# A change to a kernel

A Trainium2 kernel in Tile. Each change is traced through the code before it is run; then its result is given, and at the end why.

## The inputs

From the reference program:

~~~python
D_MODEL = 1024
BATCH = 1
SEQ = 1024
DEPTH = 1
CHUNK = 64
N_LEFT_CHUNKS = 8
HEAD_DIM = 64
N_HEADS_A = 8
N_HEADS_B = 8
WIDTH_A = N_HEADS_A * HEAD_DIM
WIDTH_B = N_HEADS_B * HEAD_DIM
MIX_WIDTH = WIDTH_A + WIDTH_B
MAX_REL = 128
Q_BLOCK = 128
D_FF = 2816
CONV_WIDTH = 3
EPS = 1e-6
NEG_INF = -1e30
kernel_name = "hybrid_chunked_stickbreaking_convffn"
_drawn_inputs = setup_inputs
def setup_inputs(seed: int = 0) -> dict:
    key = jax.random.key(seed)
    ks = jax.random.split(key, 16)
    f32 = jnp.float32
    x = jax.random.normal(ks[0], (BATCH, SEQ, D_MODEL), f32)
    norm1_g = 1.0 + 0.02 * jax.random.normal(ks[1], (DEPTH, D_MODEL), f32)
    w_in = jax.random.normal(ks[2], (DEPTH, D_MODEL, 3 * MIX_WIDTH), f32) * D_MODEL ** -0.5
    rel_bias = 0.1 * jax.random.normal(ks[3], (DEPTH, N_HEADS_A, 2 * MAX_REL + 1), f32)
    norm_a_g = 1.0 + 0.02 * jax.random.normal(ks[4], (DEPTH, WIDTH_A), f32)
    norm_b_g = 1.0 + 0.02 * jax.random.normal(ks[5], (DEPTH, WIDTH_B), f32)
    w_out = jax.random.normal(ks[6], (DEPTH, MIX_WIDTH, D_MODEL), f32) * MIX_WIDTH ** -0.5
    norm2_g = 1.0 + 0.02 * jax.random.normal(ks[7], (DEPTH, D_MODEL), f32)
    w_ffn_in = jax.random.normal(ks[8], (DEPTH, D_MODEL, 2 * D_FF), f32) * D_MODEL ** -0.5
    conv_w = jax.random.normal(ks[9], (DEPTH, CONV_WIDTH, 2 * D_FF), f32) * CONV_WIDTH ** -0.5
    conv_b = 0.01 * jax.random.normal(ks[10], (DEPTH, 2 * D_FF), f32)
    w_ffn_out = jax.random.normal(ks[11], (DEPTH, D_FF, D_MODEL), f32) * D_FF ** -0.5
    final_g = 1.0 + 0.02 * jax.random.normal(ks[12], (D_MODEL,), f32)
    return {"x": x, "norm1_g": norm1_g, "w_in": w_in, "rel_bias": rel_bias,
            "norm_a_g": norm_a_g, "norm_b_g": norm_b_g, "w_out": w_out,
            "norm2_g": norm2_g, "w_ffn_in": w_ffn_in, "conv_w": conv_w,
            "conv_b": conv_b, "w_ffn_out": w_ffn_out, "final_g": final_g}
def setup_inputs(seed=0):
    import zlib
    import numpy as np
    out = dict(_drawn_inputs(seed))
    spreads = {}
    factors = {'norm_a_g': 5.319, 'norm_b_g': 5.129, 'norm2_g': 5.023, 'conv_b': 8.0, 'final_g': 2.887}
    for name, (base, spread) in spreads.items():
        noise = np.random.default_rng([zlib.crc32(name.encode()), seed]).standard_normal(out[name].shape)
        drawn = base * np.exp(spread * noise) if base else spread * noise
        out[name] = __import__('jax').numpy.asarray(drawn.astype(out[name].dtype))
    for name, factor in factors.items():
        out[name] = (out[name] * factor).astype(out[name].dtype)
    return out
~~~

## The kernel

This version passes the check below. Parts that the changes do not touch are left out, as marked.

~~~python
from collections import deque
from contextlib import ExitStack, contextmanager
import concourse.bass as bass
import concourse.tile as tile
from concourse import mybir
from concourse._compat import with_exitstack
from concourse.masks import make_identity
F32 = mybir.dt.float32
F32R = mybir.dt.float32r
BF16 = mybir.dt.bfloat16
AF = mybir.ActivationFunctionType
ALU = mybir.AluOpType
AX = mybir.AxisListType
P = 128
T = 1024
D = 1024
KT = 8
G = 2
GW = 512
FF = 2816
NF = FF // P
EPS = 1e-6
NEG = -1e30
K_ORDER = (tuple(range(8)), (0, 4, 1, 5, 2, 6, 3, 7))
RING = 7
POOL_I = (0, 3, 6)
T_SLOTS = {
    "t2": ("s0", "s1", "s2", "s3"), "t3": ("s11", "s6", "h1", "l1"), "t4": ("h2", "l2", "x4", "x5"),
}
CHUNKS = (range(5), range(5, 10))
LAST = ((0, 3), (3, 6), (6, 8))
ORDER_B = (7, 0, 6, 1, 5, 2, 4, 3)
POOL_D = {3: (2,), 6: (6, 7), 8: (2, 4)}
RATE_B, LEAD_B = 31.0, 8.0
RATES_A, LEAD_A = (25.0, 25.0, 25.0, 21.0), 6.5
LAG = 0.25
START = 8.0
SLACK = 0.6
DRAIN = 1.6
EARLY = 2
SQ_LAG = 3
ADD_LAG = 4
WARM = 10
TAIL_A = (6, 8, 4)
X2_TAGS = ("h1", "l1", "h2", "l2", "x4", "x5", "h0", "l0")
LATE_W = ("wo6", "wo7")
H2_TAGS = {0: ("x6", "x7"), 1: ("x0", "x1"), 2: ("x2", "x3")}
C_G1, C_G2, C_GY, C_GF, C_W0, C_W1, C_W2, C_CB, C_TB = 0, 8, 16, 24, 32, 76, 120, 164, 208
C_N = 216
def r32(ap):
    return ap.bitcast(F32)
# ... lines 52 to 64 left out
):
    nc = tc.nc
    V, S, PE, GP = nc.vector, nc.scalar, nc.tensor, nc.gpsimd
    cp = ctx.enter_context(tc.tile_pool(name="cp", bufs=1))
    wp = ctx.enter_context(tc.tile_pool(name="wp", bufs=2))
    ps = ctx.enter_context(tc.tile_pool(name="ps", bufs=2, space=bass.MemoryType.PSUM))
    dp = ctx.enter_context(tc.tile_pool(name="dp", bufs=1, space=bass.MemoryType.DRAM))
    pools = {}
    @contextmanager
    def stage(name):
        with tc.tile_pool(
            name=f"{name}p", bufs=2, space=bass.MemoryType.PSUM, reuse_waits="tile"
        ) as pools["psum"]:
            with tc.tile_pool(name=f"{name}s", bufs=2, reuse_waits="tile") as pools["sbuf"]:
                yield
    def big(name):
        return pools["psum"].tile([P, 2 * GW], F32, tag="big", name=name)
    def zbank(name):
        return pools["psum"].tile([P, GW], F32, tag="z", name=name, bufs=4)
    def med(name):
        return ps.tile([P, GW], F32, tag="med", name=name)
    def pj(name):
        return ps.tile([P, GW], F32, tag="pj", name=name)
    def one(tag, name, dt=F32, shape=(P, T), pool=cp):
        return pool.tile(list(shape), dt, tag=tag, name=name)
    cst = one("cst", "cst", shape=(P, C_N))
    nc.scalar.dma_start(cst, consts)
    def c1(off):
        return cst[:, off : off + 1]
    ident = one("ident", "ident", shape=(P, P))
    make_identity(nc, ident)
    ones = one("ones", "ones", shape=(P, P))
    GP.memset(ones, 1.0)
    eps = one("eps", "eps", shape=(P, 1))
    GP.memset(eps, EPS)
    def sub(out, a, b, eng=None):
        (eng or V).tensor_tensor(out=out, in0=a, in1=r32(b), op=ALU.subtract)
    def split(hi, lo, src, eng=None):
        S.copy(hi, src)
        sub(lo, src, hi, eng)
    def weights(src, name, pool=wp, tags=("wh", "wl"), eng=None, raw=None, lo_eng=None, bufs=None):
        if raw is None:
            raw = wp.tile([P, D], F32, tag="wr", name=f"{name}_r", bufs=1)
        if src is not None:
            (eng or nc.sync).dma_start(raw, src)
        hi = pool.tile([P, D], F32R, tag=tags[0], name=f"{name}_h", bufs=bufs)
        lo = pool.tile([P, D], F32R, tag=tags[1], name=f"{name}_l", bufs=bufs)
        split(hi, lo, raw, lo_eng)
        return hi, lo
    def rows(g):
        return slice(g * GW, (g + 1) * GW)
    def mm3(outs, wh, wl, sl, mh, ml, first, last, groups=(0, 1)):
        for i, (w, t) in enumerate(((wh, mh), (wh, ml), (wl, mh))):
            for o, g in zip(outs, groups):
                PE.matmul(
                    o, w[:, sl], t[:, rows(g)],
                    start=first and i == 0, stop=last and i == 2,
                )
    def cols(k):
        return slice(k * P, (k + 1) * P)
    def root(r, sums, width):
        S.activation(r, sums, AF.Sqrt, bias=eps, scale=1.0 / width)
        V.reciprocal(r, r)
    def totals(sums, nc_, name):
        o = med(f"{name}_ms")
        for n, s in enumerate(sums):
            for c in range(nc_):
                PE.matmul(
                    o[:, 2 * c : 2 * c + 2], s[:, cols(c)], ones[:, :2],
                    start=n == 0 and c == 0, stop=n == len(sums) - 1, skip_group_check=True,
                )
        return o[:, : 2 * nc_].rearrange("p (c u) -> p c u", u=2)[:, :, 0]
    def rstd(sums, c0, c1, width, rn, name):
        root(rn[:, c0:c1], totals(sums, c1 - c0, name), width)
    def across(ob, rn, c0, c1):
        for c in range(c0, c1):
            PE.transpose(ob[:, cols(c - c0)], rn[:, c : c + 1].to_broadcast([P, P]), ident)
    def spread(rn, c0, c1, rb, name):
        ob = med(f"{name}_rb")[:, : (c1 - c0) * P]
        across(ob, rn, c0, c1)
        S.copy(rb, ob)
    def hpair(k, name, tags=None):
        th, tl = tags or (f"h{k}", f"l{k}")
        return one(th, f"{name}h{k}", F32R), one(tl, f"{name}l{k}", F32R)
# ... lines 149 to 151 left out
    with tc.tile_pool(name="kp", bufs=2) as kp:
        rb1 = kp.tile([P, T], F32, tag="rb", name="rb1", bufs=1)
        def work(tag, name, dt=F32):
            return pools["sbuf"].tile([P, 2 * GW], dt, tag=tag, name=name)
        def half_work(tag, name, dt=F32, bufs=4):
            return pools["sbuf"].tile([P, GW], dt, tag=tag, name=name, bufs=bufs)
        def slot(k, name, dt=F32):
            return one(f"x{k}", name, dt, pool=cp if k < 8 else kp) if k < 8 else kp.tile(
                [P, T], dt, tag=f"x{k}", name=name, bufs=1
            )
# ... lines 162 to 165 left out
        zero = kp.tile([P, 2 * GW], BF16, tag="tmp", name="zero", bufs=3)
# ... lines 167 to 170 left out
        def preload(src, name, tag, pool=wp, tags=("wh", "wl"), bufs=None):
            return weights(src, name, pool, tags, raw=work(tag, f"{name}_r"), bufs=bufs)
# ... lines 173 to 175 left out
        loads_order.__enter__()
        own_order = tc.manual_schedule(engines={V.engine, S.engine, GP.engine})
        own_order.__enter__()
        pre, raw = {}, {}
        for ct, name, tag in ((12, "q0", "wa"), (16, "k0", "wb")):
            raw[ct] = work(tag, f"{name}_r")
            pre[ct] = [wp.tile([P, D], F32R, tag=t, name=f"{name}_{t}") for t in ("wh", "wl")]
        xin = [slot(k, f"xin{k}") for k in range(KT)]
        hh, hl, sums = [], [], []
        def bring(t, src, r):
            nc.sync.dma_start(t[:, r], src[:, r])
        def prepare(ct, r):
            split(*(t[:, r] for t in pre[ct]), raw[ct][:, r])
        def enter(k, r):
            a, b, t = hh[k][:, r], hl[k][:, r], xin[k][:, r]
            S.activation(a, t, AF.Copy, scale=c1(C_G1 + k))
            V.scalar_tensor_tensor(
                out=b, in0=t, scalar=c1(C_G1 + k), in1=r32(a), op0=ALU.mult, op1=ALU.subtract
            )
        def square(k):
            S.activation(xin[k], xin[k], AF.Square)
        def add(k):
            if k < 2:
                sums.append(xin[k])
            else:
                V.tensor_tensor(out=sums[k % 2], in0=sums[k % 2], in1=xin[k], op=ALU.add)
# ... lines 202 to 234 left out
        V.tensor_tensor(out=sums[0], in0=sums[0], in1=sums[1], op=ALU.add)
        S.preload_act_table_set("sqrt_and_others")
        class Chain:
            def __init__(self, ops, t, after, behind, slack):
                self.ops, self.t, self.behind, self.slack = list(ops), t, behind, slack
                self.after = [a for a in after if a]
                self.begun = self.done = False
        class Flow:
            def __init__(self):
                self.now, self.free, self.chains = 0.0, dict.fromkeys("VSGDL", 0.0), []
            def add(self, *ops, after=(), behind=None, slack=0.0):
                c = Chain(ops, self.now + LAG + slack, after, behind, slack)
                self.chains.append(c)
                return c
            def start(self, c):
                if c.behind and not c.behind.begun or not all(a.done for a in c.after):
                    return None
                return max([c.t] + [self.free[e] for e in c.ops[0][0]] + [a.t for a in c.after])
            def step(self, limit=float("inf")):
                best = None
                for c in self.chains:
                    t = self.start(c)
                    if t is not None and t <= limit and (best is None or t < best[0]):
                        best = t, c
                if best is None:
                    return False
                t, c = best
                engines, busy, wait, do = c.ops.pop(0)
                do()
                c.begun = True
                for e in engines:
                    self.free[e] = t + busy
                c.t = t + busy + (wait if engines != "D" or not c.ops or c.ops[0][0] != "D" else 0)
                c.t += c.slack if c.ops and engines[0] in "GD" else 0
                if not c.ops:
                    c.done = True
                    self.chains.remove(c)
                return True
            def work(self, us):
                self.now += us
                while self.step(self.now):
                    pass
            def emit(self, *chains):
                for c in chains:
                    while not c.done:
                        if not self.step():
                            raise RuntimeError("a chain waits for what never comes")
            def need(self, *chains):
                self.emit(*chains)
                self.now = max([self.now] + [c.t for c in chains])
            def drain(self):
                while self.step():
                    pass
        flow = Flow()
        def on_v(n, do, own="V"):
            return own, n / 960 + 0.075, 0.09, do
        def on_s(n, do):
            return "S", n / 1200 + 0.1, 0.1, do
        def on_g(n, do):
            return "GL", n / 420 + 0.1, 0.1, do
        def load(kb, do, us=2.2):
            return "D", kb / 260, us, do
        class Ring:
            def __init__(self, n):
                self.users, self.last = deque([None] * n), None
            def chain(self, *ops, after=(), then=(), slack=SLACK):
                head = flow.add(ops[0], after=[self.users[0], *after], behind=self.last)
                rest = flow.add(*ops[1:], after=[head, *then], slack=slack)
                self.users.popleft()
                self.users.append(rest)
                self.last = head
                return head, rest
        class Banks:
            def __init__(self, make, wait):
                self.make, self.wait, self.users = make, wait, deque([[], []])
            def get(self, name):
                self.wait(*self.users.popleft())
                mine = []
                self.users.append(mine)
                return self.make(name), mine
# ... lines 315 to 325 left out
        def load_next(after):
            if w_list:
                src, name = w_list.pop()
                t = {}
                def begin():
                    t["r"] = wp.tile([P, D], F32, tag="wr", name=f"{name}_r", bufs=1)
                    nc.sync.dma_start(t["r"], src)
                w_next[:] = name, t, flow.add(load(512, begin), after=after)
        def fetch(queue=w_ready, pool=wp, tags=("wh", "wl"), bufs=None):
# ... lines 335 to 341 left out
            def high():
                t["h"] = pool.tile([P, D], F32R, tag=tags[0], name=f"{name}_h", bufs=bufs)
                S.copy(t["h"], t["r"])
            def low():
                t["l"] = pool.tile([P, D], F32R, tag=tags[1], name=f"{name}_l", bufs=bufs)
                sub(t["l"], t["r"], t["h"], GP)
# ... lines 348 to 351 left out
        def take(queue=w_ready):
            t, c = queue.popleft()
            flow.need(c)
            return t["h"], t["l"]
        def scaled(o, g, scale, name, t):
            t["f"] = kp.tile([P, GW], F32, tag="tmp", name=f"{name}_f{g}", bufs=3)
            V.scalar_tensor_tensor(
                out=t["f"], in0=o, scalar=scale, in1=rb1[:, rows(g)], op0=ALU.mult, op1=ALU.mult
            )
        A, B = slice(0, 64), slice(64, 128)
        qk_of, v_of, qk_chains, v_chains = {}, {}, {}, {}
        def move(t, x, y, a, b):
            return load(128, lambda: nc.sync.dma_start(r32(x[b, t]), r32(y[a, t])))
        def stack_q(n, outs):
# ... lines 366 to 368 left out
            def half(g):
                t, r = {}, rows(g)
                project = on_v(GW, lambda: scaled(outs[g], g, 0.125, f"q{n}", t))
                def low_rows(x, a, b):
                    return load(128, lambda: nc.sync.dma_start(r32(x[b, r]), t["f"][a, :]))
                if n == 0:
                    return fs.chain(
                        project,
                        on_s(GW, lambda: S.copy(qa[A, r], t["f"][A, :])),
                        on_s(GW, lambda: S.copy(qb[B, r], t["f"][B, :])),
                        on_v(GW, lambda: sub(qa[B, r], t["f"][A, :], qa[A, r]), "VL"),
                        on_v(GW, lambda: sub(qb[A, r], t["f"][B, :], qb[B, r]), "VL"),
                    )
                return fs.chain(
                    project,
                    on_s(GW, lambda: S.copy(qa[:, r], t["f"])),
                    on_v(GW, lambda: sub(t["f"].bitcast(F32R), t["f"], qa[:, r]), "VL"),
                    move(r, qb, qa, B, A),
                    low_rows(qb, B, B),
# ... lines 388 to 391 left out
        def stack_k(n, outs):
# ... lines 393 to 396 left out
            def half(g):
                t, r = {}, rows(g)
                project = on_v(GW, lambda: scaled(outs[g], g, 1.0, f"k{n}", t))
                if n == 0:
                    parts = ((ka, la, A, A), (kb, lb, B, B), (ka, la, B, A), (kb, lb, A, B))
                    return fs.chain(project, *[
                        on_s(GW, lambda x=x, h=h, s=s: S.copy(x[h, r], t["f"][s, :]))
                        for x, _, h, s in parts
                    ], *[
                        on_v(GW, lambda x=x, y=y, h=h, s=s: sub(y[h, r], t["f"][s, :], x[h, r]), "VL")
                        for x, y, h, s in parts
                    ])
                head, rest = fs.chain(
                    project,
                    on_g(230, lambda: GP.tensor_copy(ka[:, r], t["f"])),
                    on_v(GW, lambda: sub(la[:, r], t["f"], ka[:, r]), "VL"),
                )
                rest = flow.add(
# ... lines 415 to 456 left out
        def stacked(n, st, mine, ready, count):
            g = sum(c == KT for c in count) - ready
            first, rest = next(st)
            mine[g].append(first)
            qk_chains[n].append(rest)
        def project_v(n):
            us = pre if n == 0 else [take()]
            v_chains[n] = v_chains[n + 1] = []
            for i in range(2):
                v_of[n + i] = kp.tile([P, T], F32, tag="v", name=f"v{n + i}", bufs=4)
            for half_t in range(2):
                os = [None] * 2
                for u in range(2):
# ... lines 470 to 472 left out
                    for t4 in range(4):
# ... lines 474 to 489 left out
                        def evacuate(t, o):
                            for tt in (t - 1, t):
                                for i in range(2):
                                    c = (tt % 2) * 256 + i * P
                                    V.tensor_scalar(
                                        out=v_of[n + i][:, cols(tt)], in0=o[:, c : c + P],
                                        scalar1=rn1[:, tt : tt + 1], scalar2=None, op0=ALU.mult,
                                    )
                        if u == 1 and t4 % 2:
                            c = flow.add(on_v(1000, lambda t=t, o=o: evacuate(t, o)))
                            mine.append(c)
                            v_chains[n].append(c)
                        yield 1.43
        HS = (A, B)
        class BlockB:
            def __init__(self, n, i):
                self.n, self.i, self.nk, self.nm = n, i, KT - i, f"b{n}_{i}"
                self.a, self.at, self.chain = [None] * 2, [None] * 2, [None] * 2
                self.turned = []
            def scores(self, h):
                i, nk = self.i, self.nk
                qa, qb, ka, kb, la, lb = qk_of[self.n]
                q, k, l = ((qa, ka, la), (qb, kb, lb))[h]
                z, mine = bigs.get(f"z{self.nm}_{h}")
                w = nk * P
                at, parts = {
                    1: (P, ((0, 2 * P, -P),)), 5: (192, ((192, 320, 0), (GW, 320, 320))),
                }.get(nk, (0, ((0, GW, 0), (GW, w - GW, GW)) if nk > 4 else ((0, w, 0),)))
                for o, n, k0 in parts:
                    ks = slice(i * P + k0, i * P + k0 + n)
                    PE.matmul(z[:, o : o + n], q[:, cols(i)], k[:, ks], start=True, stop=False)
                    PE.matmul(z[:, o : o + n], q[:, cols(i)], l[:, ks], start=False, stop=True)
                    flow.work(n / 1200 + 0.03)
                z = z[:, at : at + w]
                a = b_acts.pop(0)
                b_acts.append(a)
                self.a[h] = a
                def shares():
                    S.activation(a[:, 1:w], z[:, 1:], AF.Sigmoid)
                    S.activation(z, z, AF.Sigmoid, scale=-1.0)
                self.chain[h] = flow.add(
                    on_s(2 * w + 150, shares),
                    on_v(2 * w + 70, lambda: V.tensor_tensor_scan(
                        out=z, data0=z, data1=first[:, :w], initial=0.0, op0=ALU.mult, op1=ALU.add
                    )),
                    on_v(w, lambda: V.tensor_tensor(
                        out=a[:, 1:w], in0=z[:, : w - 1], in1=a[:, 1:w], op=ALU.mult
                    )),
                )
                mine.append(self.chain[h])
            def turn(self, h, mate):
                ready(self.chain[h])
                self.c0 = 0
                if mate.at[h]:
                    self.c0, self.at[h] = mate.nk * P, mate.at[h]
                else:
                    self.at[h] = pools["sbuf"].tile(
                        [P, T + P], F32, tag="pt", name=f"t{self.nm}_{h}"
                    )
                for b0 in range(0, self.nk, 4):
                    tp, mine = meds.get(f"tp{self.nm}_{h}_{b0}")
                    m = min(4, self.nk - b0)
                    for b in range(m):
                        PE.transpose(tp[:, cols(b)], self.a[h][:, cols(b0 + b)], ident)
                    flow.work(0.109 * m)
                    o = self.at[h][:, self.c0 + b0 * P : self.c0 + (b0 + m) * P]
                    tp = tp[:, : m * P]
                    mine.append(flow.add(on_s(m * P, lambda o=o, tp=tp: S.copy(o, tp))))
                    self.turned += mine
            def output(self, yy):
                ready(*self.turned)
                i, nk = self.i, self.nk
                v = v_of[self.n]
                for j in range(nk):
                    for h in range(2):
                        off = (i + j) * P + h * 64
                        PE.matmul(
                            yy[HS[h], :], v[:, off : off + 64],
                            self.at[h][:, self.c0 + j * P : self.c0 + (j + 1) * P],
                            start=j == 0, stop=j == nk - 1, skip_group_check=True,
                        )
                flow.work(0.218 * nk + 0.15)
        def load_bias(p):
            bias = kp.tile([P, 2, 2 * P], F32, tag="eb", name=f"bias{p}")
            def tail(h):
                V.tensor_scalar(
                    out=bias[:, h, :], in0=bias[:, h, :], scalar1=c1(C_TB + 2 * p + h),
                    scalar2=None, op0=ALU.subtract,
                )
            bias_of[p] = bias, flow.add(
                load(256, lambda: nc.sync.dma_start(bias, toep[:, 2 * p : 2 * p + 2, :])),
                *(on_v(2 * P, lambda h=h: tail(h)) for h in range(2)),
                on_g(80, lambda: [GP.memset(bias[64:128, h, 0:64], NEG) for h in range(2)]),
            )
        class BlockA:
            def __init__(self, p, i):
                self.p, self.i, self.n = p, i, p + 4
                self.nk = min(KT - i, 5)
                self.cost = self.nk / 30
                self.pr, self.chain, self.turned = [None] * 2, [None] * 2, []
            def scores(self, h):
                p, i, nk = self.p, self.i, self.nk
# ... lines 592 to 612 left out
                st = kp.tile([P, 4], F32, tag="st", name=f"st{nm}", bufs=4)
                pr = pools["sbuf"].tile([P, 5 * P], F32, tag="ws", name=f"p{nm}", bufs=3)
# ... lines 615 to 618 left out
                def mask():
                    if nk == 5:
                        V.memset(s[0:64, 1, 256:320], NEG)
                    V.tensor_tensor(out=near, in0=near, in1=bb, op=ALU.add)
                def top():
                    V.tensor_reduce(
                        out=st[:, 0:1], in_=full, axis=AX.XY if nk == 5 else AX.X, op=ALU.max,
                        negate=True,
                    )
                w = nk * P
                share = on_s(
                    w + 60, lambda: S.activation(pr[:, :w], pr[:, :w], AF.Copy, scale=st[:, 2:3])
                ) if h else on_v(w, lambda: V.tensor_scalar(
                    out=pr[:, :w], in0=pr[:, :w], scalar1=st[:, 2:3], scalar2=None, op0=ALU.mult
                ))
                self.chain[h] = flow.add(
                    on_v(2 * P + 100 * (nk == 5), mask),
                    on_v(w, top),
                    on_s(w + 170, lambda: S.activation(
                        po, full, AF.Exp, bias=st[:, 0:1], accum_out=st[:, 1:2]
                    )),
                    on_v(8, lambda: V.reciprocal(st[:, 2:3], st[:, 1:2])),
                    share,
                    after=[bias_of[p][1]],
                )
                mine.append(self.chain[h])
            def turn(self, h):
                nk, nm = self.nk, f"a{self.p}_{self.i}"
                m = min(nk, 4)
                ready(self.chain[h])
                if h == 0:
                    self.pt = pools["sbuf"].tile([P, 10, P], F32, tag="pt", name=f"pt{nm}")
                turns = [(f"{h}", 4 * h, [(h, b) for b in range(m)])]
                if h == 1 and nk == 5:
                    turns.append(("2", 8, [(b, 4) for b in range(2)]))
                for name, c0, parts in turns:
                    tp, mine = meds.get(f"tp{nm}_{name}")
                    for b, (src, c) in enumerate(parts):
                        PE.transpose(tp[:, cols(b)], self.pr[src][:, cols(c)], ident)
                    flow.work(0.109 * len(parts))
                    w = len(parts)
                    o, tp = self.pt[:, c0 : c0 + w, :], tp[:, : w * P]
                    mine.append(flow.add(on_s(w * P, lambda o=o, tp=tp: S.copy(o, tp))))
                    self.turned += mine
            def output(self, yy):
# ... lines 664 to 677 left out
        def flow_totals(sums, name, out, extra=()):
# ... lines 679 to 686 left out
            if extra:
                op = on_v(4, lambda: V.tensor_tensor(out=out, in0=out, in1=o, op=ALU.add))
            else:
                op = on_v(4, lambda: V.tensor_copy(out, o))
            mine.append(flow.add(op, after=extra))
            return mine[0]
        def flow_root(r, after):
            return flow.add(
                on_s(1300, lambda: S.activation(r, r, AF.Sqrt, bias=eps, scale=1.0 / 512)),
                on_v(8, lambda: V.reciprocal(r, r)),
                after=after,
            )
        def flow_spread(rn, g, rb, name):
            ob, mine = meds.get(f"{name}_rb")
            across(ob, rn, 4 * g, 4 * g + 4)
            flow.work(0.44)
            mine.append(flow.add(on_s(GW, lambda: S.copy(rb, ob))))
            return mine[0]
        def prepare_b(g):
            r = rows(g)
            for i in range(4, 8):
                if g == 0:
                    yh[i], yl[i] = hpair(i, "y")
                def begin(i=i):
                    for t, x in zip(spill[i - 4], (yh[i], yl[i])):
                        nc.sync.dma_start(r32(x[:, r]), t[:, r])
                yb_chains[i, g] = flow.add(load(512, begin), after=[spilled[i - 4]])
        def out_part(wh, wl, base, d, g, name):
# ... lines 715 to 730 left out
            def scale():
                t["f"] = kp.tile([P, GW], F32, tag="tmp", name=f"{name}f_{d}_{g}", bufs=3)
                V.tensor_tensor(out=t["f"], in0=o, in1=rb[:, rows(g)], op=ALU.mult)
            first, rest = fs.chain(
                on_v(GW, scale),
                on_v(GW, lambda: V.tensor_tensor(out=x, in0=x, in1=t["f"], op=ALU.add), "VL"),
                after=[rb_chains[g]], then=[x2_chains[d]], slack=0.0,
            )
            mine.append(first)
            x2_chains[d, g] = rest
            yield 0.68
        def load_x2(d):
            x2[d] = one(X2_TAGS[d], f"x2_{d}")
            x2_chains[d] = flow.add(load(512, lambda: nc.sync.dma_start(x2[d], xT[d])))
        def out_b(dps):
            for dp in dps:
                wh, wl = take()
                ds = (2 * dp, 2 * dp + 1)
                for d in ds:
                    if d not in x2:
                        load_x2(d)
                for g in range(G):
                    for d in ds:
                        yield from out_part(wh, wl, 4, d, g, "pb")
                fetch()
        oq, ok = (big(f"{w}0_p") for w in "qk")
# ... lines 757 to 765 left out
        flow.free.update(V=START, S=START)
# ... lines 767 to 782 left out
        at = {"qk": -1, "av": -1}
        def filler():
            yield from v0
            for n in range(1, 8):
                if n % 2 == 0:
                    while at["av"] < n - 3:
                        yield None
                    yield from project_v(n)
                yield from project_qk(n)
            yield from out_b(range(EARLY))
            while at["qk"] < 6:
                yield None
            yield from out_b(range(EARLY, 4))
        fill = filler()
        done = [0.0]
        def run(amount):
            done[0] -= amount
            while done[0] < 0:
                c = next(fill, None)
                if c is None:
                    done[0] = 0.0
                    return
                done[0] += c
        def ready(*chains):
            for c in chains:
                while not c.done or c.t > flow.now + 0.3:
                    us = next(fill, None)
                    if us is None:
                        break
                    done[0] += us
            flow.need(*chains)
        def need(n):
            def missing():
                return len(qk_of.get(n, ())) < 6 or len(qk_chains[n]) < 4 - 2 * (n == 0) or n not in v_of
            while missing():
                c = next(fill)
                if c is not None:
                    done[0] += c
                elif missing():
                    raise RuntimeError("the filler waits for attention that waits for it")
        meds, bigs = Banks(med, ready), Banks(big, ready)
        spill = [
            [dp.tile([P, T], F32, tag=f"s{n}{i}", name=f"spill{n}_{i}") for i in range(2)]
            for n in range(4)
        ]
        spilled = [None] * 4
        x2_d = [dp.tile([P, T], F32, tag=f"x2{d}", name=f"x2d{d}") for d in range(KT)]
        def finish_b(n, y):
            gain, parts = c1(C_GY + 4 + n), []
            def half(r):
                t = {}
                def tile_(i):
                    t[i] = kp.tile([P, GW], F32R, tag="tmp", name=f"yb{n}_{i}_{r.start}", bufs=3)
                    return t[i]
                def low():
                    V.scalar_tensor_tensor(
                        out=tile_(1), in0=y[:, r], scalar=gain, in1=r32(t[0]),
                        op0=ALU.mult, op1=ALU.subtract,
                    )
                def keep(i):
                    return load(256, lambda: nc.sync.dma_start(spill[n][i][:, r], r32(t[i])))
                hi, kept = fs.chain(
                    on_s(GW, lambda: S.activation(tile_(0), y[:, r], AF.Copy, scale=gain)), keep(0),
                    after=y_chains[n],
                )
                return [kept, fs.chain(on_v(GW, low, "VL"), keep(1), after=[hi])[1]]
            parts = [half(r) for r in halves]
            ops = [on_s(GW, lambda r=r: S.activation(y[:, r], y[:, r], AF.Square)) for r in halves]
            if n:
                ops.append(on_g(T, lambda: GP.tensor_tensor(out=yb_of[0], in0=yb_of[0], in1=y, op=ALU.add)))
            spilled[n] = flow.add(*ops, after=sum(parts, []) + spilled[n - 1 : n], slack=SLACK)
        with stage("b"):
            b_acts = [pools["sbuf"].tile([P, T], F32, tag=f"b{i}", name=f"acts{i}", bufs=1) for i in range(3)]
            for t in b_acts:
                GP.memset(t[:, :1], 0.0)
            first = pools["sbuf"].tile([P, T], BF16, tag="first", name="first", bufs=1)
            GP.memset(first, 0.0)
            GP.tensor_copy(first[:, :P], ident)
            units = [BlockB(n, i) for n in range(4) for i in ORDER_B]
            items = [(u, h) for j in range(0, len(units), 2) for h in range(2) for u in units[j : j + 2]]
            run(LEAD_B)
            ending = []
            for b in range(len(items) + 3):
                cur, h = items[b] if b < len(items) else (None, 0)
                step = (RATE_B / 16 if cur else DRAIN) / (1.5 if b < 2 else 3)
                if cur:
                    n = cur.n
                    if n not in yb_of:
                        need(n)
                        ready(*qk_chains[n])
                        yb_of[n] = kp.tile([P, T], F32, tag=f"y{(0, 1, 2, 1)[n]}", name=f"y{n}", bufs=1)
                        at["qk"] = n - 1
                    cur.scores(h)
                    if b == len(items) - 8:
                        load_bias(0)
                    if b == len(items) - 1:
                        at["qk"] = 3
                run(step)
                if ending:
                    pair, ending = ending, []
                    n = pair[0].n
                    if pair[0].i == ORDER_B[0]:
                        ready(*v_chains[n])
                    yy, mine = meds.get(f"y{pair[0].nm}")
                    i0, i1 = sorted(o.i for o in pair)
                    for o in pair:
                        o.output(yy[:, cols(o.i == i1)])
                    def copy(y=yb_of[n], yy=yy, i0=i0, i1=i1):
                        V.tensor_copy(
                            y.rearrange("p (c t) -> p c t", t=P)[:, i0 : i1 + 1 : i1 - i0, :],
                            yy[:, : 2 * P].rearrange("p (c t) -> p c t", t=P),
                        )
                    mine.append(flow.add(on_v(2 * P, copy)))
                    y_chains.setdefault(n, []).append(mine[0])
                    if pair[-1].i == ORDER_B[-1]:
# ... lines 898 to 913 left out
        def add_last(g):
            flow.need(yq_chains[0])
            rn_chains["a", g] = flow_totals(
                yq_of[3], f"na{g}", rn3[:, 4 * g : 4 * g + 4], [rn_chains["a", g]]
            )
        def collect(p, i, yy, mine):
            r, ops = rows(i // 4), []
            def copy():
                if i % 4 == 1:
                    yq_of[p] = kp.tile([P, GW], F32, tag="sq", name=f"yq{p}_{i}", bufs=1)
                V.tensor_copy(yq_of[p][:, (i % 4 - 1) * P : (i % 4 + 1) * P], yy[:, : 2 * P])
            c = flow.add(on_v(2 * P, copy), after=yq_chains)
            mine.append(c)
            yq_chains[0] = c
            if i % 4 == 1:
                return
            if i == 3:
                yh[p] = kp.tile([P, T], F32R, tag=f"y{p}", name=f"yh{p}", bufs=1)
                if p < 2:
                    yl[p] = work("wq", f"yl{p}", F32R)
                else:
                    yl[p] = kp.tile([P, T], F32R, tag="v", name=f"yl{p}", bufs=4)
                if p == 0:
                    sq_of[0] = kp.tile([P, T], F32, tag="y3", name="sq_a", bufs=1)
            gain, yhr, ylr, sq = c1(C_GY + p), yh[p][:, r], yl[p][:, r], sq_of[0][:, r]
            def low():
                V.scalar_tensor_tensor(
                    out=ylr, in0=yq_of[p], scalar=gain, in1=r32(yhr), op0=ALU.mult, op1=ALU.subtract
                )
            ops = [
                on_s(GW, lambda: S.activation(yhr, yq_of[p], AF.Copy, scale=gain)),
                on_v(GW, low, "VL"),
                on_s(GW, lambda: S.activation(yq_of[p] if p else sq, yq_of[p], AF.Square)),
            ]
            if 0 < p < 3:
                ops.append(on_g(GW, lambda: GP.tensor_tensor(out=sq, in0=sq, in1=yq_of[p], op=ALU.add)))
            yq_chains[0] = flow.add(*ops, after=[c])
            last_sum[p, i // 4] = yq_chains[0]
        for b in range(len(blocks) + 2):
# ... lines 953 to 970 left out
            if cur and cur.i == 2:
                if cur.p < 3:
                    load_bias(cur.p + 1)
                if cur.p == 1:
                    flow.need(rn_chains["b"])
                    rbb = kp.tile([P, T], F32, tag="v", name="rbb", bufs=4)
# ... lines 977 to 1012 left out
        rba = kp.tile([P, T], F32, tag="rb", name="rba", bufs=1)
# ... lines 1014 to 1028 left out
        def norm_part(d, r, accs, pool, name):
            x2_part(x2, d, r, accs, pool, name)
        def x2_part(x2, d, r, accs, pool, name, sq=None):
            own = KT - len(accs)
            if d == 0 or d > own:
                S.activation(accs[max(d - own, 0)], x2[d][:, r], AF.Square)
            else:
                if sq is None:
                    sq = pool.tile([P, GW], F32, tag="sq", name=f"{name}_sq{d}", bufs=1)
                sq = sq[:, : r.stop - r.start]
                S.activation(sq, x2[d][:, r], AF.Square)
                GP.tensor_tensor(out=accs[0], in0=accs[0], in1=sq, op=ALU.add)
        wa = []
        acc0 = kp.tile([P, 2 * GW], F32, tag="v", name="n2_acc0", bufs=4)
# ... lines 1043 to 1067 left out
        def first_weights(ct):
            up_w[ct] = weights(None, f"up{ct}", raw=up_r[ct])
        for g in range(G):
            if g == 1:
                at1 = wp.tile([P, 2 * GW], F32, tag="wr", name="n2_at1", bufs=1)
                accs[1] = [at1[:, rows(i)] for i in range(2)]
                up_r = {ct: kp.tile([P, D], F32, tag="v", name=f"up{ct}_r", bufs=4) for ct in (0, NF)}
# ... lines 1075 to 1090 left out
    with stage("ffn"):
        fp = pools["sbuf"]
        def at(slot, name, dt=F32):
            pool = wp if slot == "wr" else fp if slot[0] == "s" else cp
            return pool.tile([P, T], dt, tag=slot, name=name, bufs=1)
        def minus(out, a, b, eng):
            eng.tensor_tensor(out=out, in0=a, in1=b, op=ALU.subtract)
        def plus(out, a, b, eng):
            eng.tensor_tensor(out=out, in0=a, in1=b, op=ALU.add)
        def piece(src, name, eng=None):
            h, l = [fp.tile([P, GW], F32R, tag=t, name=f"{name}{t}", bufs=RING) for t in ("ph", "pl")]
            split(h, l, src, eng)
            return h, l
        act_d = [dp.tile([P, T], F32, tag=f"a{f}", name=f"act{f}") for f in range(NF)]
        tt, up_p, up_raw = {}, {}, {}
        scratch = [at(f"s{12 + i}", f"scr{i}") for i in range(2)]
        RAWS = (("s4", "s5"), ("wr", "h0"))
        def load_up(f):
            up_raw[f] = [at(t, f"up{ct}_r") for t, ct in zip(RAWS[f % 2], (f, NF + f))]
            for t, ct in zip(up_raw[f], (f, NF + f)):
                nc.sync.dma_start(t, w_up[ct])
        class Left:
            def __init__(self, f):
                self.f = f
                self.g, self.v = up_raw.pop(f)
                self.p = up_p[f] = {}
                self.src = {
                    "a11": self.g[:, lo], "a12": self.g[:, hi], "s1": self.v[:, lo], "s2": self.g[:, lo],
                    "s3": self.g[:, lo], "s4": self.g[:, hi], "a22": self.v[:, hi],
                }
            def whole_high(self):
                self.w = [wp.tile([P, D], F32R, tag=t, name=f"up{self.f}{t}") for t in ("wh", "wl")]
                S.copy(self.w[0], self.g)
            def whole_low(self):
                wh, wl = self.w
                sub(wl, self.g, wh)
                self.p["a11"], self.p["a12"] = (wh[:, lo], wl[:, lo]), (wh[:, hi], wl[:, hi])
            def make(self, what, eng=None):
                g, v = self.g, self.v
                if what == "s1":
                    plus(v[:, lo], v[:, lo], v[:, hi], eng or V)
                elif what == "s2":
                    minus(g[:, lo], v[:, lo], g[:, lo], eng or V)
                elif what == "s4":
                    minus(g[:, hi], g[:, hi], g[:, lo], eng or V)
                else:
                    minus(g[:, lo], v[:, hi], g[:, lo], eng or V)
            def high(self, what):
                h, l = [
                    fp.tile([P, GW], F32R, tag=t, name=f"u{what}_{self.f}{t}", bufs=RING)
                    for t in ("ph", "pl")
                ]
                self.p[what] = h, l
                S.copy(h, self.src[what])
            def low(self, what, eng=None):
                h, l = self.p[what]
                sub(l, self.src[what], h, eng)
        def raw_t1(k):
            return scratch[k // 2][:, halves[k % 2]]
        def combine(what, k):
            a, b, t1 = x2[k], x2[k + 4], raw_t1(k)
            if what == "t2":
                minus(t1, a[:, hi], a[:, lo], V)
                minus(a[:, hi], b[:, hi], a[:, hi], V)
                minus(b[:, hi], b[:, hi], t1, V)
            src = {"t2": b[:, hi], "t3": a[:, hi], "t4": b[:, lo]}[what]
            t = tt[what, k] = at(T_SLOTS[what][k], f"{what}_{k}", F32R)
            S.copy(t[:, lo], src)
            return lambda: sub(t[:, hi], src, t[:, lo])
        def combine_all(what):
            low = None
            for k in range(4 if what == "t4" else 0):
                minus(x2[k + 4][:, lo], x2[k + 4][:, lo], x2[k + 4][:, hi], V)
            for k in range(4):
                nxt = combine(what, k)
                if low:
                    low()
                low = nxt
                yield
            low()
        def right(what, k):
            if (what, k) in tt:
                t = tt[what, k]
                return t[:, lo], t[:, hi]
            pair, r = {
                "b11": (hp2[k], lo), "t1": (hp2[k], hi), "b21": (hp2[k + 4], lo),
                "b22": (hp2[k + 4], hi),
            }[what]
            return pair[0][:, r], pair[1][:, r]
        def product(o, f, left, what, start=True):
            wh, wl = up_p[f].pop(left)
            for k in range(4):
                bh, bl = right(what, k)
                for i, (w, t) in enumerate(((wh, bh), (wh, bl), (wl, bh))):
                    PE.matmul(
                        o, w[:, cols(k)], t, start=start and k == 0 and i == 0,
                        stop=k == 3 and i == 2, skip_group_check=True,
                    )
        class Finish:
            def __init__(self, f, cg, cv):
                self.f, self.c, self.t = f, {"g": cg, "v": cv}, {}
            def ct(self, w):
                return self.f if w == "g" else NF + self.f
            def first(self, w):
                slot = "s9" if w == "g" else "l0" if self.f and self.f % 2 == 0 else "s10"
                ct, t = self.ct(w), at(slot, f"{w}t{self.f}")
                self.t[w] = t
                S.activation(t, self.c[w], AF.Identity, bias=c1(C_CB + ct), scale=c1(C_W2 + ct))
            def taps(self, w):
                ct, o, t = self.ct(w), self.c[w], self.t[w]
                for lag, c in ((1, C_W1), (2, C_W0)):
                    V.scalar_tensor_tensor(
                        out=t[:, : T - lag], in0=o[:, lag:], scalar=c1(c + ct),
                        in1=t[:, : T - lag], op0=ALU.mult, op1=ALU.add,
                    )
            def silu(self):
                S.activation(self.t["g"], self.t["g"], AF.Silu)
            def gate(self):
                V.tensor_tensor(out=self.t["v"], in0=self.t["v"], in1=self.t["g"], op=ALU.mult)
                nc.sync.dma_start(act_d[self.f], self.t["v"])
        def up_first():
# ... lines 1212 to 1218 left out
            def weights1(n):
                w1[n] += [piece(raws[n][:, r], f"up1_{n}{i}") for i, r in enumerate(halves)]
            def plain(o, w, k, g, first, last, r=None):
                wh, wl = w
                for i, (a, t) in enumerate(((wh, 0), (wh, 1), (wl, 0))):
                    PE.matmul(
                        o, a[:, cols(k if r is None else r)], hp2[k][t][:, rows(g)],
                        start=first and i == 0, stop=last and i == 2,
                    )
# ... lines 1228 to 1263 left out
            def product_1(n, bank):
                os = [bank(f"u1_{n}{g}") for g in range(G)]
                for k in range(KT):
                    for g in range(G):
                        plain(os[g], w1[n][k // 4], k, g, k == 0, k == KT - 1, k % 4)
                return lambda: [S.copy(c[1][n][:, rows(g)], os[g]) for g in range(G)]
# ... lines 1270 to 1404 left out
        def load_down(p, what, slot):
            f = 2 * p + what // 2
            t = at(slot, f"dr{p}_{what}")
            nc.sync.dma_start(t, act_d[f] if what % 2 else w_dn[f])
            dn_raw[p, what], where[p, what] = t, slot
        def high(src, name):
            n = n_piece[0] % (RING + 4)
            n_piece[0] += 1
            if n < RING:
                h, l = [fp.tile([P, GW], F32R, tag=t, name=f"{name}{t}", bufs=RING) for t in ("ph", "pl")]
            else:
                if (n - RING) % 2 == 0:
                    halves_of[0] = [
                        wp.tile([P, D], F32R, tag=t, name=f"{name}{t}") for t in ("wh", "wl")
# ... lines 1419 to 1456 left out
        def banks(which):
            n = len(bank)
            if which:
                return [med(f"dm{n}_{i}") for i in range(2)] + [pj(f"dj{n}_{i}") for i in range(2)]
            return [zbank(f"dz{n}_{i}") for i in range(4)]
        def collect(c, i, o, m):
            if i in (0, 5):
                u = u2n[m // 2][:, halves[m % 2]]
                if (c, i) == (0, 0):
                    S.copy(u, o[m])
                else:
                    plus(u, u, o[m], V)
            else:
                x, r = {1: (4, hi), 2: (0, lo), 3: (0, hi), 4: (4, hi), 6: (4, lo)}[i]
                plus(x2n[x + m][:, r], x2n[x + m][:, r], o[m], V)
        def spread_u2(d, r, m):
            u = u2n[m // 2][:, halves[m % 2]]
            plus(x2n[d + m][:, r], x2n[d + m][:, r], u, V)
# ... lines 1475 to 1477 left out
        def step_down():
            e = next(ready, None)
            now = prepare_down(e) if e else None
            if now:
                next(now)
            if "low" in steps:
                next(steps.pop("low"))
            if now:
                steps["low"] = now
# ... lines 1487 to 1491 left out
        def freed(i, p):
            if p < 5:
                free = {5: (1, 0), 6: (3, 2)}.get(i, ())
                if i == 6 and p:
                    return
                for n in free:
                    if waiting:
                        load_down(*waiting.pop(0), where[p, n])
            elif i == 5 and p in (5, 6):
                f = 2 * NP + p - 5
                last_x[f] = [at(where[p, n], f"lx{f}_{n}", F32R) for n in (1, 0)]
                late.append(lambda f=f: split(*last_x[f], last_raw[f][1]))
        NP = 10
        last_w, last_x, last_raw = {}, {}, {}
        def load_last():
            for n, f in enumerate((2 * NP, 2 * NP + 1)):
                last_raw[f] = [at(where[1 + n, k], f"lr{f}_{k}") for k in (2, 3)]
                for t, src in zip(last_raw[f], (w_dn[f], act_d[f])):
                    nc.sync.dma_start(t, src)
                last_w[f] = [at(where[3 + n, k], f"lw{f}_{k}", F32R) for k in (2, 3)]
                late.append(lambda f=f: split(*last_w[f], last_raw[f][0]))
        def last_down(chunk, x2):
# ... lines 1514 to 1520 left out
            def final(c0, c_end):
# ... lines 1522 to 1528 left out
                rb = fp.tile([P, GW], F32, tag="eb", name=f"n3_{c0}_rbs", bufs=1)[:, :n]
# ... lines 1530 to 1544 left out
            def go(steps):
                for _ in range(steps):
                    while todo and next(todo[0], 1):
                        todo.pop(0)
# ... lines 1549 to 1584 left out
                def after(n):
                    pass
# ... lines 1587 to 1657 left out
    def a(name):
        return np.asarray(inputs[name])
    def cols(v):
        return v.reshape(-1, P).T
    def tiles(w):
        k, n = w.shape
        return w.reshape(k // P, P, n // P, P).transpose(2, 1, 0, 3).reshape(n // P, P, k)
# ... lines 1665 to 1689 left out
def kernel(**inputs):
# ... lines 1691 to 1695 left out
    for name, v in _layout(inputs).items():
        v = _np.ascontiguousarray(v)
        arrays[f"in_{name}_dram"] = v
        args.append(
            nc.dram_tensor(f"in_{name}_dram", v.shape, mybir.dt.from_np(v.dtype), kind="ExternalInput").ap()
        )
    out = nc.dram_tensor("out_0_dram", (KT, P, T), F32, kind="ExternalOutput").ap()
# ... lines 1703 to 1707 left out
~~~

## The check

Each version is built for the chip and then run in the instruction-level simulator with its race detector on. The run must end, and the outputs must be finite and agree with the reference within bounds. A version can fail by a data race, a semaphore race, a deadlock, NaN or inf, wrong values, a read of memory that it has not written, or a refusal by the build. The simulator fills memory that was never written with NaN and refuses most reads of bytes that still belong to an earlier tile. Tile gives a tile its slot at its first write; tiles of one tag take their slots in the order in which the code first writes them, while other ready work may be reordered; a deadlock over slots is found when the kernel is built.

## Change 1, to the kernel above

~~~diff
--- before.py
+++ after.py
@@ -4,7 +4,7 @@
 import concourse.tile as tile
 from concourse import mybir
 from concourse._compat import with_exitstack
-from concourse.masks import make_identity
+from concourse.masks import make_identity, make_lower_triangular
 F32 = mybir.dt.float32
 F32R = mybir.dt.float32r
 BF16 = mybir.dt.bfloat16
@@ -524,19 +524,20 @@
                 a = b_acts.pop(0)
                 b_acts.append(a)
                 self.a[h] = a
-                def shares():
-                    S.activation(a[:, 1:w], z[:, 1:], AF.Sigmoid)
-                    S.activation(z, z, AF.Sigmoid, scale=-1.0)
                 self.chain[h] = flow.add(
-                    on_s(2 * w + 150, shares),
+                    on_s(w + 75, lambda: S.activation(z, z, AF.Sigmoid, scale=-1.0)),
                     on_v(2 * w + 70, lambda: V.tensor_tensor_scan(
-                        out=z, data0=z, data1=first[:, :w], initial=0.0, op0=ALU.mult, op1=ALU.add
-                    )),
-                    on_v(w, lambda: V.tensor_tensor(
-                        out=a[:, 1:w], in0=z[:, : w - 1], in1=a[:, 1:w], op=ALU.mult
+                        out=a[:, 1 : w + 1], data0=z, data1=first[:, :w], initial=1.0, op0=ALU.mult,
+                        op1=ALU.max,
                     )),
                 )
                 mine.append(self.chain[h])
+                self.chain[h] = flow.add(
+                    on_v(w, lambda: V.tensor_tensor(
+                        out=a[:, 1:w], in0=a[:, 1:w], in1=a[:, 2 : w + 1], op=ALU.subtract
+                    ), "VL"),
+                    after=[self.chain[h]],
+                )
             def turn(self, h, mate):
                 ready(self.chain[h])
                 self.c0 = 0
@@ -852,12 +853,12 @@
                 ops.append(on_g(T, lambda: GP.tensor_tensor(out=yb_of[0], in0=yb_of[0], in1=y, op=ALU.add)))
             spilled[n] = flow.add(*ops, after=sum(parts, []) + spilled[n - 1 : n], slack=SLACK)
         with stage("b"):
-            b_acts = [pools["sbuf"].tile([P, T], F32, tag=f"b{i}", name=f"acts{i}", bufs=1) for i in range(3)]
+            b_acts = [pools["sbuf"].tile([P, T + 1], F32, tag=f"b{i}", name=f"acts{i}", bufs=1) for i in range(3)]
             for t in b_acts:
                 GP.memset(t[:, :1], 0.0)
             first = pools["sbuf"].tile([P, T], BF16, tag="first", name="first", bufs=1)
             GP.memset(first, 0.0)
-            GP.tensor_copy(first[:, :P], ident)
+            make_lower_triangular(nc, first[:, :P])
             units = [BlockB(n, i) for n in range(4) for i in ORDER_B]
             items = [(u, h) for j in range(0, len(units), 2) for h in range(2) for u in units[j : j + 2]]
             run(LEAD_B)
~~~

### Trace

1. The hunks, in order.
 - Import: adds `make_lower_triangular`.
 - `BlockB.scores`: drops the write of sigmoid(z) into `a[:, 1:w]`. The scan now goes from PSUM `z` to SBUF `a[:, 1 : w + 1]`, with `initial=1.0` and `op1=ALU.max`.
 - `BlockB.scores`, after `mine.append`: a second chain subtracts `a[:, 2 : w + 1]` from `a[:, 1:w]` in place.
 - Stage "b": tags `b0`, `b1`, `b2` grow from `[P, T]` to `[P, T + 1]`.
 - `first[:, :P]` becomes a triangle instead of the identity.

2. The old result is worked out first. With `first[:, :P]` the identity and initial 0, row p of the scan is 0 for t < p, 1 at t = p, and then the product of sigmoid(-z_j) for p < j <= t. Call it S_t. The old weight at c >= 1 is S_{c-1} * sigmoid(z_c), so it is 0 for c <= p. Column 0 is the memset zero.

3. The new scan takes state_t = max(z_t * state, first[p, t]). With ones at t <= p, row 5 runs: t=0 gives max(z_0, 1) = 1, and the same through t=5. At t=6 the mask is 0, giving z_6; at t=7, z_6*z_7. Row 0 is 1 at t=0 and then products. Row 127 stays 1 through t=127. Columns from P on have mask 0, and max with 0 leaves a nonnegative product. For c > p the subtraction gives S_{c-1} - S_{c-1}*sigmoid(-z_c) = S_{c-1}*sigmoid(z_c), the old weight. For c <= p it gives 1 - 1 = 0 exactly. The two formulas agree.

4. Does the mask have that orientation and its diagonal? Rows are partitions and p >= t is the lower triangle; the name and the `first[:, :P]` argument fit. Without a diagonal, state at t = p would be z_p, every row would get a nonzero weight on itself, and values would be wrong. The helper's body and defaults are not printed and the Trainium skill does not say. The usual meaning of lower triangular ones includes the diagonal. This stays the main open point. Zeros and ones are exact in BF16.

5. Cancellation: S lies in [0, 1], so a difference carries an absolute error near 6e-8. Weights for the nearest keys are of order sigmoid of moderate scores. The earliest token (i = 7, p = 127) has no allowed key, and its row is exactly zero, as before, so RMS scaling does not blow up noise there. The ScalarE table for sigmoid has its own small error, and using sigmoid(-z) alone even makes the weights consistent. No wrong value of note follows.

6. Column extents. For nk = 8, w = 1024: the scan writes columns 1..1024 of a 1025-column tile; the subtraction reads 2..1024 as in1 and writes 1..1023. For nk = 5, w = 640: `z[:, 192:832]` is covered by the matmuls at 192..511 and 512..831. For nk = 1, w = 128: `z[:, 128:256]` is covered, the scan writes 1..128, and the subtraction writes 1..127. `turn` transposes columns 0..w-1. Column 0 comes from `GP.memset(t[:, :1], 0.0)` and no later line writes it. Column w keeps a leftover S_{w-1} that nothing transposes, and the next user's scan writes each column it reads. No unwritten byte is read.

7. Is the in-place overlap safe? in1 runs one element ahead of the output. Element c is read as in1 at the preceding step and as in0 at its own step, then written. The overlap would be dangerous in a two-port split, but the Trainium skill's VectorE page gives `tensor_tensor` no 2x_2P mode, and fp32 rules out 2x_1P. A single ascending stream reads each value before it is replaced. The scan reads z and writes a different memory, so it has no overlap at all.

8. Operand rules. The scan has one PSUM input, `z`, and one SBUF input, `first`, and writes fp32 SBUF at byte offset 4, element aligned. The subtraction has two SBUF inputs, both starting at partition 0, so the differing-quadrant hang does not arise. `max` with `mult` in the scan is a plain ALU pair, though no printed line uses that pair; a refusal is unlikely. ScalarE still writes fp32 PSUM in place.

9. Chains and banks. `mine.append(self.chain[h])` runs while `self.chain[h]` is still the scan chain, so `bigs.get` waits for the scan, the last reader of `z`. The subtraction does not touch `z`, so freeing the bank then is right. `after=[self.chain[h]]` is evaluated before the assignment, so it names the scan chain and no chain waits for itself. `"VL"` is in `dict.fromkeys("VSGDL", 0.0)`. `turn` calls `ready(self.chain[h])`, which now is the subtraction, so transposes are written after it.

10. Could the subtraction of item b be emitted after the scan of item b+3 on the same act tile? Item 0 uses b0, items 1 and 2 use b1 and b2, item 3 uses b0 again. The calls of `turn` lie in left-out lines. In the old code the first write of `a` was the leading ScalarE operation of the chain; the new first write is the second operation, on V, hence later. Any placement of `turn` that protected the old write protects this one, and `turn` itself forces the subtraction out. Reads of `a` by PE against the new scan are ordered by Tile's tracked dependencies, as is the scan-to-subtraction read on V.

11. Removed work: the only `a` write by ScalarE is gone, and its readers now depend on V. Setup: `GP.memset(first, 0.0)` precedes the helper, and `first` is read only by scans issued afterwards; whichever engine the helper uses, Tile orders its write before them. The memset is also complete over columns P..T-1. Growth is 4 bytes per tile before padding, under 100 bytes in total over three tiles, and the full stage total cannot be formed.

12. Weighing: the recurrence, extents, overlap and chain order all close. The riskiest new access is the shifted in-place subtraction, closed by `tensor_tensor` streaming in one ascending pass and by `scores` writing columns 1..w first. What remains is the unseen default of the triangle helper, which would give wrong values, and, less likely, a refusal of `max` in the scan. The forecast is a pass.

Verdict before the run: it passes the check (chance of passing: 88 in 100).

### Result

The version passed the check. It also gave the right result on a Trainium2 chip.

## Why change 1 passed

A near version was refused by the build:

~~~text
AssertionError: tensor_tensor: in0 and in1 cannot both be in PSUM; an instruction reads at most one non-scalar input from PSUM (copy one to SBUF first)
  line 443, in project_qk: flow.work(0.68)
  line 275, in work: while self.step(self.now):
  line 263, in step: do()
  line 532, in <lambda>: on_v(w, lambda: V.tensor_tensor(
~~~

From that version to this one:

~~~diff
--- before.py
+++ after.py
@@ -528,11 +528,15 @@
                     on_s(w + 75, lambda: S.activation(z, z, AF.Sigmoid, scale=-1.0)),
                     on_v(2 * w + 70, lambda: V.tensor_tensor_scan(
-                        out=z, data0=z, data1=first[:, :w], initial=1.0, op0=ALU.mult, op1=ALU.max
-                    )),
-                    on_v(w, lambda: V.tensor_tensor(
-                        out=a[:, 1:w], in0=z[:, : w - 1], in1=z[:, 1:], op=ALU.subtract
+                        out=a[:, 1 : w + 1], data0=z, data1=first[:, :w], initial=1.0, op0=ALU.mult,
+                        op1=ALU.max,
                     )),
                 )
                 mine.append(self.chain[h])
+                self.chain[h] = flow.add(
+                    on_v(w, lambda: V.tensor_tensor(
+                        out=a[:, 1:w], in0=a[:, 1:w], in1=a[:, 2 : w + 1], op=ALU.subtract
+                    ), "VL"),
+                    after=[self.chain[h]],
+                )
             def turn(self, h, mate):
                 ready(self.chain[h])
@@ -850,5 +854,5 @@
             spilled[n] = flow.add(*ops, after=sum(parts, []) + spilled[n - 1 : n], slack=SLACK)
         with stage("b"):
-            b_acts = [pools["sbuf"].tile([P, T], F32, tag=f"b{i}", name=f"acts{i}", bufs=1) for i in range(3)]
+            b_acts = [pools["sbuf"].tile([P, T + 1], F32, tag=f"b{i}", name=f"acts{i}", bufs=1) for i in range(3)]
             for t in b_acts:
                 GP.memset(t[:, :1], 0.0)
~~~

The build allows a VectorE instruction at most one non-scalar input from PSUM. The message states this rule, and the PSUM page agrees, adding that trn2 reads the second such input as zeros without an error. The near version broke it: its scan wrote `out=z`, and the subtraction read `in0=z[:, : w - 1], in1=z[:, 1:]`, two PSUM views. The assertion names that `tensor_tensor`.

Here the scan writes `out=a[:, 1 : w + 1]`, so the subtraction reads two SBUF views, both from partition 0. The scan's only PSUM input is `data0=z` (`first` is SBUF). The shift by one needs w + 1 columns. At nk = 8 that is 1025, which `[P, T + 1]` supplies.

The in-place subtraction reads `a[:, 2 : w + 1]` one element ahead of what it writes. fp32 `tensor_tensor` has no two-port mode per the VectorE page, so no second half is written early. `mine` still holds the scan chain, the last reader of `z`, while `self.chain[h]` becomes the subtraction that `turn` waits for. Adjacent states differ by S_{c-1}·sigmoid(z_c) above the diagonal and by 0 elsewhere, the old weights.

The trace in hindsight. The forecast was right. Step 8 decided it: one PSUM input in the scan, two SBUF inputs in the subtraction, which is where the near version was refused. Steps 3, 6, 7 and 9 close the algebra, extents, overlap and bank release. One detail of step 4 is false: without a diagonal, not every row would get a weight on itself. Row 0's own weight is column 0, which stays the memset zero; its state would start at z_0 and scale its later weights instead. The values would be wrong either way, so the conclusion of the step stands. Step 4 guessed that `make_lower_triangular` includes the diagonal, since its body is not printed, and step 8 guessed that `max` is accepted in the scan; the passing run and the right result on the chip settle both. Step 10 rested partly on the left-out calls of `turn`, and step 11 could not form the stage's space total; the build accepted it.

To carry over. When a VectorE chain is rewritten to combine two views of one intermediate, check that the intermediate is not in PSUM. If it moves to SBUF with a shift, check the extra column, the in-place direction and which chain frees the bank.
